# A change to a kernel

A Trainium2 kernel in Tile. Each change is traced through the code before it is run; then its result is given, and at the end why.

## The inputs

From the reference program:

~~~python
D_MODEL = 2048
BATCH = 1
SEQ = 512
DEPTH = 1
CHUNK = 64
D_RWKV = D_MODEL // 2
D_HGRN = D_MODEL - D_RWKV
RWKV_HEAD = 64
RWKV_HEADS = D_RWKV // RWKV_HEAD
DECAY_RANK = max(32, int(round(1.8 * D_RWKV ** 0.5 / 32)) * 32)
A_RANK = max(32, int(round(1.8 * D_RWKV ** 0.5 / 32)) * 32)
VRES_RANK = max(32, int(round(1.3 * D_RWKV ** 0.5 / 32)) * 32)
HGRN_EXPAND = 128
HGRN_HEADS = D_HGRN // HGRN_EXPAND
HGRN_HEAD_V = D_HGRN // HGRN_HEADS
RWKV_COLS = 4 * D_RWKV + DECAY_RANK + A_RANK
HGRN_COLS = 4 * D_HGRN
IN_COLS = RWKV_COLS + HGRN_COLS
ALPHA = (2 * DEPTH) ** 0.25
BETA = (8 * DEPTH) ** -0.25
LN_EPS = 1e-5
GN_EPS = 64e-5
RMS_EPS = 1e-5
LB_FLOOR = 1e-30
kernel_name = "rwkv7_hgrn2_parallel_deepnorm"
~~~

The reference program's inputs, by name, type and shape:

~~~text
x: float32 [1, 512, 2048]
w_in: float32 [1, 2048, 8320]
shift_mu: float32 [1, 4224]
w_decay0: float32 [1, 1024]
w_decay_up: float32 [1, 64, 1024]
a0: float32 [1, 1024]
a_up: float32 [1, 64, 1024]
k_k: float32 [1, 1024]
k_a: float32 [1, 1024]
r_k: float32 [1, 1024]
ln_x_w: float32 [1, 1024]
ln_x_b: float32 [1, 1024]
v_mix0: float32 [0, 1024]
v_mix_down: float32 [0, 1024, 32]
v_mix_up: float32 [0, 32, 1024]
lb_logits: float32 [1, 1024]
g_norm_w: float32 [1, 1024]
w_out: float32 [1, 2048, 2048]
ln_w: float32 [1, 2048]
ln_b: float32 [1, 2048]
~~~

## The kernel

This version passes the check below.

~~~python
import math
import concourse.bass as bass
import concourse.tile as tile
from concourse import mybir
from concourse._compat import with_exitstack
F32 = mybir.dt.float32
F32R = mybir.dt.float32r
U8 = mybir.dt.uint8
AF = mybir.ActivationFunctionType
ALU = mybir.AluOpType
AX = mybir.AxisListType
PSUM = bass.MemoryType.PSUM
P = 128
T = 512
D = 2048
KT = D // P
DR = 1024
NPAIR = 8
NHEAD = 8
C = 64
NCH = T // C
LEVELS = (1, 2, 4, 8, 16, 32, 64)
DECAY = math.exp(-0.5)
ALPHA = 2.0 ** 0.25
LN_EPS = 1e-5
GN_EPS = 64e-5
RMS_EPS = 1e-5
HALF = 1024
PC_MU, PC_W0, PC_A0, PC_KK, PC_KA, PC_RK, PC_GW, PC_GB, PC_LB, PC_HW, NPC = (
    0, 33, 41, 49, 57, 65, 73, 81, 89, 97, 105)
def _order():
    o = [("w", 0)]
    for g in range(NPAIR // 2):
        for p in (2 * g, 2 * g + 1):
            o += [("k", p), ("r", p), ("v", p)]
            if g:
                o.append(("z", p - 2))
        o += [("q", 2 * g), ("f", 2 * g), ("g", 2 * g), ("i", g)]
        o += [("q", 2 * g + 1), ("f", 2 * g + 1), ("g", 2 * g + 1)]
    return o + [("z", NPAIR - 2), ("z", NPAIR - 1)]
SETS = {AF.Sigmoid: ("sigmoid",), AF.Tanh: ("exp", "sigmoid"), AF.Exp: ("exp",)}
class Plan:
    AFTER = {"pe": 0.2, "act": 0.145, "dve": 0.13, "pool": 0.06, "dma": 0.0, None: 0.1}
    TO_PE = 0.12
    LEAD = 0.05
    SLACK = 0.6
    EARLY = 0.1
    def __init__(self, room):
        self.clock = {"pe": 0.0, "dve": 0.0, "act": 0.0, "pool": 0.0, "dma": 0.0}
        self.table = None
        self.queues = []
        self.ready, self.busy = {}, {}
        self.room = room
        self.slots = {tag: [(0, 0.0)] * n for tag, n in room.items()}
        self.count, self.used = 0, {}
    def start(self, e, op):
        t = 0.0
        for r in op.reads:
            t = max(t, self.seen(r, e))
        for w in op.writes:
            x, by = self.busy.get(w, (0.0, e))
            if e != "pe" or by is None:
                t = max(t, x if by == e else x + self.AFTER[by])
        return t
    def seen(self, name, e):
        x, by = self.ready.get(name, (-1.0, None))
        if by == e == "pe":
            return x
        return x + self.AFTER[by] + (self.TO_PE if e == "pe" else 0.0)
    def best(self, op):
        c = []
        for e, cost, f in op.ways:
            if op.table and self.table not in op.table:
                cost += 1.3
            r = self.start(e, op)
            s = max(r, self.clock[e])
            c.append((s + cost, s, r, e, f))
        return min(c, key=lambda x: x[0])
    def issue(self, op, way=None):
        end, s, r, e, f = way or self.best(op)
        if e=="pe" and s>self.clock["pe"]+0.01:
            import sys
            self.lead=getattr(self,"lead",0)+s-self.clock["pe"]
        f()
        if op.table and self.table not in op.table:
            self.table = op.table[0]
        self.clock[e] = end
        self.count += 1
        for x in op.reads + op.writes:
            self.used[x] = self.count
        for w in op.writes:
            self.ready[w] = (end, e)
            self.busy[w] = (end, e)
        for x in op.reads:
            if self.busy.get(x, (0.0, e))[0] <= end:
                self.busy[x] = (end, e)
    def fetched(self, tile, size):
        self.clock["dma"] = max(self.clock["dma"], self.clock["pe"]) + size * 128 / 360e3
        self.ready[tile.tensor.name] = (self.clock["dma"] + 2.0, "dma")
    def queue(self):
        self.queues.append([])
        return self.queues[-1]
    def add(self, queue, gen):
        queue.append([gen, None, False])
    def free(self, tag, n=1):
        return len(self.slots[tag]) >= n
    def step(self, th):
        now = self.clock["pe"]
        gen, item, held = th
        if not held:
            item = next(gen, StopIteration)
            if item is StopIteration:
                th[0] = None
                return True
            th[1:] = item, True
        if callable(item):
            if not item():
                return False
        else:
            way = self.best(item)
            end, s, r, e, f = way
            if e == "pe":
                if r > now + self.LEAD:
                    return False
            elif s > now + self.SLACK or r > max(self.clock[e], now) + self.EARLY:
                return False
            self.issue(item, way)
        th[2] = False
        return True
    def pump(self):
        moved = False
        for q in self.queues:
            while q and self.step(q[0]):
                moved = True
                if q[0][0] is None:
                    q.pop(0)
        return moved
    def until(self, test):
        idle = 0
        while not test():
            if self.pump():
                idle = 0
            else:
                self.clock["pe"] += 0.05
                import sys
                f=sys._getframe(1)
                kk=(f.f_code.co_name,f.f_lineno)
                self.idle=getattr(self,"idle",{})
                self.idle[kk]=self.idle.get(kk,0)+0.05
                idle += 1
                if idle > 4000:
                    raise RuntimeError("no thread can go on")
    def run(self, gen):
        for item in gen:
            if callable(item):
                self.until(item)
            else:
                self.issue(item)
class Op:
    def __init__(self, ways, reads, writes, table=None):
        def key(ap):
            return getattr(ap, "tensor", ap).name
        self.ways, self.table = ways, table
        self.reads, self.writes = [key(a) for a in reads], [key(a) for a in writes]
@with_exitstack
def mixer_kernel(ctx, tc, x_t, x_r, w_all, par, up, ln_wb, consts, hmask, out):
    nc = tc.nc
    pe, sc_e, dve, pool = nc.tensor, nc.scalar, nc.vector, nc.gpsimd
    cpool = ctx.enter_context(tc.tile_pool(name="cpool", bufs=1))
    spool = ctx.enter_context(tc.tile_pool(name="spool", bufs=1))
    ppool = ctx.enter_context(tc.tile_pool(name="ppool", bufs=1, space=PSUM))
    dpool = ctx.enter_context(tc.tile_pool(name="dpool", bufs=1, space=bass.MemoryType.DRAM))
    ctx.enter_context(tc.manual_schedule())
    def LOG(*a):
        print(f"{plan.clock['pe']:7.1f}", *a, "   free", {k:len(plan.slots[k]) for k in ("t","q4","big","inv","g","mix","main","acc")})
    uid = [0]
    def nm(s):
        uid[0] += 1
        return f"{s}{uid[0]}"
    PBUFS = {"main": 4, "acc": 2, "mix": 2}
    BUFS = {"t": 16, "q4": 6, "big": 1, "inv": 2, "ia": 1, "g": 4, "wr": 2, "wh": 3, "wl": 3, "pf": 1,
            "pc": 4, "up": 1, "uph": 1, "mv": 4, "rs": 8, "scan": 2, "sm": 2, "ksq": 2, "tot": 2}
    plan = Plan({**BUFS, **PBUFS})
    tags = {}
    def st(tag, shape, dt=F32):
        return spool.tile(shape, dt, tag=tag, name=nm(tag), bufs=BUFS[tag])
    def take(tag, shape=(P, T), dt=F32):
        if not plan.free(tag):
            raise RuntimeError(f"no room: {tag}")
        slot = min(plan.slots[tag])
        plan.slots[tag].remove(slot)
        if tag in PBUFS:
            t = ppool.tile(list(shape), dt, tag=tag, name=nm(tag), bufs=PBUFS[tag])
        else:
            t = st(tag, list(shape), dt)
        name = t.tensor.name
        plan.busy[name] = (slot[1], None)
        tags[name] = tag
        return t
    def drop(*tiles):
        for t in tiles:
            name = t.tensor.name
            plan.slots[tags.pop(name)].append((plan.used.get(name, plan.count), plan.busy[name][0]))
    def room(**need):
        return lambda: all(plan.free(tag, n) for tag, n in need.items())
    def has(S, *names):
        return lambda: all(n in S for n in names)
    def landed(*tiles):
        names = [getattr(t, "tensor", t).name for t in tiles]
        def test():
            now = plan.clock["pe"] + plan.LEAD
            if not plan.free("mix") or min(plan.slots["mix"])[1] + 0.15 > now:
                return False
            return all(n in plan.ready and plan.seen(n, "pe") <= now for n in names)
        return test
    def size(ap):
        n = 1
        for s in ap.shape[1:]:
            n *= s
        return n
    def mm(o, l, r, start=True, stop=True, **kw):
        n = max(size(l), size(r), 32) / 600.0
        return Op([("pe", n / 4 if r.dtype == F32R else n,
                    lambda: pe.matmul(o, l, r, start=start, stop=stop, **kw))], [l, r], [o])
    def tr(o, i):
        return Op([("pe", 0.11, lambda: pe.transpose(o, i, ident))], [i], [o])
    def act_way(o, i, f, scale=1.0, bias=0.0):
        cost = 0.1 + size(o) * 0.00083
        if f == AF.Copy:
            return "act", cost, lambda: sc_e.activation(o, i, f, scale=scale)
        return "act", cost, lambda: sc_e.activation(o, i, f, scale=scale, bias=bias)
    def act(o, i, f, scale=1.0, bias=0.0):
        return Op([act_way(o, i, f, scale, bias)], [i], [o], SETS.get(f))
    def dve_op(reads, o, f, n=None, per=0.00105):
        return Op([("dve", 0.08 + (n or size(o)) * per, f)], reads, [o])
    def tt(o, a, b, f=ALU.mult):
        return dve_op([a, b], o, lambda: dve.tensor_tensor(o, a, b, f))
    def ts(o, a, s1, s2, f1, f2=None):
        if f2 is None:
            return dve_op([a], o, lambda: dve.tensor_scalar(o, a, s1, None, f1), per=0.0008)
        return dve_op([a], o, lambda: dve.tensor_scalar(o, a, s1, s2, f1, f2), per=0.0008)
    def stt(o, a, s, b, f1, f2):
        return dve_op([a, b], o, lambda: dve.scalar_tensor_tensor(o, a, s, b, f1, f2))
    def red(o, i):
        return dve_op([i], o, lambda: dve.tensor_reduce(o, i, AX.X, ALU.add), size(i))
    def cpred(o, m, i):
        return dve_op([i], o, lambda: dve.copy_predicated(o, m, i))
    def dtr(o, i):
        return dve_op([i], o, lambda: dve.transpose(o, i))
    def dve_tt_way(o, a, b, f=ALU.mult):
        return "dve", 0.08 + size(o) * 0.00105, lambda: dve.tensor_tensor(o, a, b, f)
    def pool_tt_way(o, a, b, f=ALU.mult):
        return "pool", 0.1 + size(o) * 0.0022, lambda: pool.tensor_tensor(o, a, b, f)
    def pool_tt(o, a, b, f):
        return Op([pool_tt_way(o, a, b, f)], [a, b], [o])
    def rsqrt(o, i):
        return Op([("pool", 0.2 + size(o) * 0.166,
                    lambda: pool.tensor_tensor(o, i, mhalf[:, : size(o)], ALU.pow))], [i], [o])
    def memset(o, v):
        return Op([("pool", 0.1, lambda: pool.memset(o, v))], [], [o])
    def copy(o, i, scale=1.0):
        if scale != 1.0:
            f = lambda: dve.tensor_scalar(o, i, scale, None, ALU.mult)
        else:
            f = lambda: dve.tensor_copy(o, i)
        return Op([act_way(o, i, AF.Copy, scale), ("dve", 0.08 + size(o) * 0.00105, f)], [i], [o])
    splits = plan.queue()
    evacs = plan.queue()
    def split(hi, lo, raw):
        yield act(hi, raw, AF.Copy)
        yield tt(lo, raw, hi.bitcast(F32), ALU.subtract)
    def wide(tag):
        return spool.tile([P, T], F32R, tag=tag, name=nm(tag), bufs=KT)
    xh, xl = [wide("xh") for _ in range(KT)], [wide("xl") for _ in range(KT)]
    raws, parts = {}, {}
    nload = w_all.shape[0]
    QT = HALF // 2
    def load(j):
        if j < nload:
            raws[j] = st("wr", [P, HALF])
            nc.sync.dma_start(raws[j], w_all[j])
            plan.fetched(raws[j], 4 * HALF)
    def ready(i, tags=("wh", "wl")):
        if i < 2 * nload and i not in parts:
            parts[i] = tuple(st(t, [P, QT], F32R) for t in tags)
            def run():
                yield from split(*parts[i], raws[i // 2][:, i % 2 * QT : i % 2 * QT + QT])
                if i % 2:
                    load(i // 2 + 2)
            plan.add(splits, run())
    def three(ps, lh, ll, rh, rl, first, last):
        n = size(rh)
        for i, (l, r) in enumerate(((lh, rh), (lh, rl), (ll, rh))):
            plan.clock["pe"] += n / 2370.0
            pe.matmul(ps, l, r, start=first and i == 0, stop=last and i == 2)
            plan.pump()
        if last:
            plan.ready[ps.tensor.name] = plan.busy[ps.tensor.name] = (plan.clock["pe"], "pe")
    def by_now(t):
        n = t.tensor.name
        return n in plan.ready and plan.seen(n, "pe") <= plan.clock["pe"] + plan.LEAD
    def part(i, width):
        ready(i)
        hi, lo = parts[i]
        plan.until(lambda: by_now(lo))
        return (hi.rearrange("p (k c) -> p k c", c=width), lo.rearrange("p (k c) -> p k c", c=width))
    def main_ps(tags=("main",)):
        def test():
            now = plan.clock["pe"]
            return [t for t in tags if plan.free(t) and min(plan.slots[t])[1] + 0.15 <= now]
        plan.until(test)
        return take(min(test(), key=lambda t: min(plan.slots[t])[1]))
    def proj(u, hook=None):
        ps = main_ps()
        for j in range(4):
            if hook:
                hook(j)
            hi, lo = part(4 * u + j, P)
            for kk in range(4):
                if kk == 1:
                    ready(4 * u + j + 1)
                if kk == 2:
                    ready(4 * u + j + 2)
                k = 4 * j + kk
                three(ps, hi[:, kk], lo[:, kk], xh[k], xl[k], k == 0, k == KT - 1)
        return ps
    def rows(q, width, lh, ll, fin, order=range(KT), hook=None, tags=("main",), early=None):
        pss = []
        per = QT // width
        for j in range(KT // per):
            if hook:
                hook(j)
            hi, lo = part(q + j, width)
            for t in range(4):
                if j == 0:
                    pss.append(main_ps(tags)[:, :width])
                if early:
                    for i in early[j][t - 1 : t]:
                        ready(q + i, ("t", "t") if i in IN_T else ("wh", "wl"))
                elif 0 < t < 3:
                    ready(q + j + t)
                sl = slice(t * P, t * P + P)
                for kk in range(per):
                    n = j * per + kk
                    k = order[n]
                    three(pss[t], lh[k][:, sl], ll[k][:, sl], hi[:, kk], lo[:, kk], n == 0, n == KT - 1)
                if j == KT // per - 1:
                    fin(t, pss[t])
    nunit = [0]
    def unit(n=1):
        u = nunit[0]
        nunit[0] += n
        return u
    cst = cpool.tile([P, 4 * P + T], F32, tag="cst", name="cst")
    ident = cst[:, 0:P]
    ones_blk = cst[:, P : 2 * P]
    ones_all = cst[:, 2 * P : 3 * P]
    mask_r = cst[:, 3 * P : 4 * P]
    reset = cst[:, 4 * P : 4 * P + T]
    ones_r = cpool.tile([P, P], F32R, tag="ones_r", name="ones_r")
    hm = cpool.tile([P, 64 * len(LEVELS)], U8, tag="hm", name="hm")
    pr = cpool.tile([P, NPC], F32, tag="pr", name="pr")
    om = cpool.tile([P, 33], F32, tag="om", name="om")
    half = cpool.tile([P, 8, 8], F32, tag="half", name="half")
    mhalf = cpool.tile([P, 8], F32, tag="mhalf", name="mhalf")
    lw = cpool.tile([P, 6, 8], F32, tag="lw", name="lw")
    olb, lbm = lw[:, 4], lw[:, 5]
    HW0, HA0, HKA, HRK, HGW, HGB, HHW, HOKA = range(8)
    def hcol(i, p):
        return half[:, i, p : p + 1]
    def pcol(base, p):
        return pr[:, base + p : base + p + 1]
    def constants():
        raw = st("ksq", [P, T])[:, : 64 * len(LEVELS)]
        for t, a in ((pr, par), (cst, consts), (raw, hmask)):
            nc.sync.dma_start(t, a)
            plan.fetched(t, 4 * size(t))
        yield ts(om, pr[:, PC_MU : PC_MU + 33], -1.0, 1.0, ALU.mult, ALU.add)
        for i, c in enumerate((PC_W0, PC_A0, PC_KA, PC_RK, PC_GW, PC_GB, PC_HW)):
            yield ts(half[:, i], pr[:, c : c + 8], 0.5, None, ALU.mult)
        yield ts(half[:, HOKA], half[:, HKA], -1.0, 1.0, ALU.mult, ALU.add)
        yield memset(mhalf, -0.5)
        yield dve_op([raw], hm, lambda: dve.tensor_copy(hm, raw))
        yield act(ones_r, ones_blk, AF.Copy)
    def lower_bounds():
        l = pr[:, PC_LB : PC_LB + 8]
        yield tt(lw[:, 0], l, l, ALU.max)
        yield tt(lw[:, 1], l, lw[:, 0], ALU.subtract)
        yield act(lw[:, 1], lw[:, 1], AF.Exp)
        yield dve_op([lw], lw, lambda: dve.reciprocal(lw[:, 2], lw[:, 1]), 8)
        yield tt(lw[:, 2], lw[:, 2], lw[:, 1])
        yield tt(lw[:, 3], lw[:, 2], lw[:, 2], ALU.subtract)
        yield ts(lw[:, 4], lw[:, 3], -1.0, 1.0, ALU.mult, ALU.add)
        yield ts(lw[:, 5], lw[:, 3], 1e-30, None, ALU.max)
    def chunks(t):
        return t.rearrange("p (c s) -> p c s", s=C)
    RESERVE = 4
    def evac_room(n=1):
        return lambda: plan.free("t", n + RESERVE)
    def shift(ps, col, put):
        def run():
            yield evac_room()
            t = take("t")
            yield act(t, ps, AF.Identity, scale=om[:, col : col + 1])
            yield stt(t[:, 1:], ps[:, : T - 1], pcol(PC_MU, col), t[:, 1:], ALU.mult, ALU.add)
            drop(ps)
            put(t)
        plan.add(evacs, run())
    gated = [None] * KT
    SPILL = (0, 1, 2, 3, 4, 5, 8, 9, 10, 11, 12, 13)
    spill = dpool.tile([len(SPILL), P, T], F32, tag="spill", name="spill")
    def put_gated(k, g):
        gated[k] = g
        if k in SPILL:
            nc.gpsimd.dma_start(spill[SPILL.index(k)], g)
            drop(g)
    scores = {}
    def rwkv_prep(S, p):
        yield room(t=3, q4=2, up=1, uph=1, pf=1, rs=1, ksq=1)
        upw = take("up", [P, 2, P])
        nc.sync.dma_start(upw, up[p])
        plan.fetched(upw, 8 * P)
        ar = take("q4", [P, NCH, 2 * C])
        bk = take("q4", [P, NCH, 2 * C])
        a, sg, kx2 = take("t"), take("t"), take("t")
        uph = take("uph", [P, 2, P], F32R)
        yield act(uph, upw, AF.Copy)
        for i, own in enumerate((slice(64, 128), slice(0, 64))):
            yield tt(uph[own, i], upw[own, i], uph[own, i].bitcast(F32), ALU.subtract)
        drop(upw)
        yield has(W, "wa")
        LOG("prep", p)
        for i, (o, xs, own, h) in enumerate(((sg, wah, slice(0, 64), HW0), (a, aah, slice(64, 128), HA0))):
            yield landed(uph, xs, wal)
            ps = take("mix")
            yield mm(ps, uph[:, i], xs, stop=False)
            yield mm(ps, uph[own, i], wal[own], start=False)
            yield act(o, ps, AF.Tanh, scale=0.5, bias=hcol(h, p))
            drop(ps)
        drop(uph)
        yield Op([act_way(sg, sg, AF.Identity, bias=1.0),
                  ("dve", 0.08 + T * 0.0008, lambda: dve.tensor_scalar(sg, sg, 1.0, None, ALU.add))], [sg], [sg])
        yield Op([("dve", 1.15, lambda: dve.tensor_tensor_scan(sg, reset, sg, 0.0, ALU.mult, ALU.add))],
                 [sg], [sg])
        pf = take("pf", [P, NCH, C + 1])
        yield memset(pf[:, :, 0:1], 1.0)
        yield has(S, "k")
        k = S["k"]
        yield act(kx2, k, AF.Identity, scale=pcol(PC_KK, p))
        yield landed(kx2)
        pss = take("mix")
        for j in range(4):
            yield tr(pss[:, j * P : j * P + P], kx2[:, j * P : j * P + P])
        sq = take("ksq")
        yield act(sq, pss, AF.Square)
        drop(pss)
        rs = take("rs", [P, 8])
        yield red(rs, sq.rearrange("p (i f) -> p i f", f=64))
        yield ts(rs, rs, 1e-24, None, ALU.max)
        yield rsqrt(rs, rs)
        rn = sq
        yield act(pf[:, :, 1:], chunks(sg), AF.Exp, scale=-DECAY / 2)
        yield act(sg, sg, AF.Exp, scale=DECAY / 2)
        pinv = sg
        S["pc"] = pc = take("pc", [P, NCH])
        yield copy(pc, pf[:, :, C])
        yield copy(rn.rearrange("p (i f) -> p i f", f=64), rs[:, :, None].to_broadcast([P, 8, 64]))
        yield landed(rn)
        psn = take("mix")
        for j in range(4):
            yield tr(psn[:, j * P : j * P + P], rn[:, j * P : j * P + P])
        kap = kx2
        yield tt(kap, kap, psn)
        drop(psn, rs, sq)
        yield tt(ar[:, :, :C], chunks(kap), pf[:, :, :C])
        yield stt(kap, a, 1.0, kap, ALU.add, ALU.mult)
        yield stt(bk[:, :, :C], chunks(kap), 0.5, chunks(pinv), ALU.mult, ALU.mult)
        yield ts(a, a, hcol(HKA, p), hcol(HOKA, p), ALU.mult, ALU.add)
        yield tt(k, k, a)
        yield tt(bk[:, :, C:], chunks(k), chunks(pinv))
        drop(a, kap, pinv)
        o = S["ot"] = take("t")
        S["o"] = o.rearrange("p (j f) -> p j f", f=P)
        yield has(S, "r")
        r = S["r"]
        yield tt(ar[:, :, C:], chunks(r), pf[:, :, 1:])
        drop(pf)
        yield stt(r, r, hcol(HRK, p), k, ALU.mult, ALU.mult)
        drop(k)
        S["ar"], S["bk"] = ar, bk
        odd = p % 2
        if odd == 0:
            yield room(big=1)
            scores[p // 2] = take("big", [P, 32, P])
        sc = scores[p // 2]
        for c4 in range(0, NCH, 4):
            pss = []
            for h in range(2):
                hs = slice(h * 64, h * 64 + 64)
                yield landed(bk, ar)
                ps = take("mix")
                pss.append(ps)
                for c in range(c4, c4 + 4):
                    yield mm(ps[:, (c - c4) * P : (c - c4 + 1) * P], bk[hs, c], ar[hs, c])
            for h in range(2):
                i0 = odd * 16 + h * NCH + c4
                yield tt(sc[:, i0 : i0 + 4], pss[h].rearrange("p (i f) -> p i f", f=P),
                         mask_r[:, None, :].to_broadcast([P, 4, P]))
                drop(pss[h])
        S["scored"] = True
        LOG("scored", p)
        yield has(S, "v")
        yield room(ksq=2)
        rh, rl = (take("ksq", [P, T], F32R) for _ in range(2))
        yield from split(rh, rl, r)
        yield landed(rh, rl, S["v"])
        psb = take("mix")
        yield mm(psb, ones_r, rh, stop=False)
        yield mm(psb, ones_r, rl, start=False)
        drop(rh, rl)
        yield tt(r, psb, S["v"])
        drop(psb)
        S["bv"] = r
        LOG("prepdone",p)
    def rwkv_invert(sc):
        yield room(inv=2)
        a_i = take("inv", [64, 32, 32])
        tmp = take("inv", [64, HALF])
        for q in range(2):
            qs = slice(32 * q, 32 * q + 32)
            yield dtr(a_i[qs], sc[qs, :, qs].rearrange("p i t -> p t i"))
        yield memset(a_i.rearrange("p t s -> p (t s)")[:, ::33], 1.0)
        for i in range(1, 31):
            n = 31 - i
            w = tmp[:, : n * i].rearrange("p (t c) -> p t c", c=i)
            yield tt(w, a_i[:, i + 1 :, i, None].to_broadcast([64, n, i]),
                     a_i[:, i, None, :i].to_broadcast([64, n, i]))
            yield tt(a_i[:, i + 1 :, :i], a_i[:, i + 1 :, :i], w, ALU.add)
        t11 = tmp[0:32].rearrange("p (s i) -> p s i", i=32)
        yield dtr(t11, a_i[0:32].rearrange("p t s -> p s t"))
        for q in (1, 0):
            qs = slice(32 * q, 32 * q + 32)
            yield dtr(sc[qs, :, qs].rearrange("p i t -> p t i"), a_i[qs])
        drop(a_i)
        yt = tmp[32:64].rearrange("p (i f) -> p i f", f=32)
        for i0 in (0, 16):
            yield landed(sc, tmp)
            pt = take("mix")
            py = pt.rearrange("p (i f) -> p i f", f=32)
            for i in range(i0, i0 + 16):
                yield mm(py[32:64, i - i0], sc[0:32, i, 32:64], t11[:, :, i])
            yield copy(yt[:, i0 : i0 + 16], py[32:64])
            drop(pt)
        for i0 in (0, 16):
            yield landed(sc, tmp)
            pt = take("mix")
            px = pt.rearrange("p (i f) -> p i f", f=32)
            for i in range(i0, i0 + 16):
                yield mm(px[0:32, i - i0], yt[:, i], sc[32:64, i, 32:64])
            yield copy(sc[0:32, i0 : i0 + 16, 32:64], px[0:32])
            drop(pt)
        drop(tmp)
    hc = [slice(64 * h, 64 * h + 64) for h in range(2)]
    def rwkv_scan(S, half, sc):
        yield has(S, "v")
        yield room(scan=1)
        pc, ar, bk, v = S["pc"], S["ar"], S["bk"], S["v"]
        o_all = S["o"]
        own = take("scan", [P, 8, P])
        zs, bts, bds, rt = [own[:, i] for i in range(3)], [own[:, 3], own[:, 4]], [own[:, 5], own[:, 6]], own[0:64, 7]
        zt = {}
        def turn(c):
            if c % 2 == 0:
                yield landed(v)
                pv = take("mix")
                yield tr(pv[:, :P], v[:, c * C : (c + 2) * C])
                for j in range(2):
                    zt[c + j] = zs[(c + j) % 3]
                    yield copy(zt[c + j][64:128], pv[64 * j : 64 * j + 64, :P])
                drop(pv)
            yield landed(bk)
            pb = take("mix")
            yield tr(pb[:, :P], bk[:, c])
            yield copy(bts[c % 2], pb[:, :P])
            drop(pb)
        yield from turn(0)
        bd = None
        for c in range(NCH):
            inst = [half * 16 + h * NCH + c for h in range(2)]
            z, bt = zt[c], bts[c % 2]
            yield lambda: plan.free("acc")
            px = take("acc")
            if c > 0:
                yield mm(px[:, :P], ar[:, c], bd)
            for h in range(2):
                yield mm(px[0:64, hc[h]], sc[64:128, inst[h], 0:64], z[64:128, hc[h]],
                         start=(c == 0), skip_group_check=True)
            yield copy(rt, px[0:64, :P], scale=-1.0)
            if c < NCH - 1:
                bn = bds[c % 2]
                if c == 0:
                    yield memset(bds[0], 0.0)
                    yield memset(bds[1], 0.0)
                else:
                    yield act(bn, bd, AF.Copy, scale=pc[:, c : c + 1])
                yield from turn(c + 1)
            yield landed(rt)
            psa = take("mix")
            for h in range(2):
                yield mm(psa[0:64, hc[h]], sc[0:64, inst[h], 0:64], rt[:, hc[h]])
            yield copy(z[0:64], psa[0:64, :P])
            drop(psa)
            if c < NCH - 1:
                yield landed(z, bt)
                pd = take("mix")
                yield mm(pd[:, :P], bt, z)
            for h in range(2):
                yield mm(px[64:128, hc[h]], sc[:, inst[h], 64:128], z[:, hc[h]],
                         start=(c == 0), skip_group_check=True)
            if c < NCH - 1:
                for h in range(2):
                    yield stt(bn[hc[h], hc[h]], pd[hc[h], hc[h]], pc[hc[h], c : c + 1],
                              bn[hc[h], hc[h]], ALU.mult, ALU.add)
                drop(pd)
                bd = bn
            yield copy(o_all[64 * (c % 2) : 64 * (c % 2) + 64, c // 2], px[64:128, :P])
            drop(px)
        drop(ar, bk, own, pc, v)
    def rwkv_finish(S, p):
        o_all = S["o"]
        yield room(sm=1, ksq=1)
        og = o_all.rearrange("p j (h i) -> p (j h) i", i=64)
        sm = take("sm", [P, 3, 8])
        sq = take("ksq", [P, 8, 64])
        yield red(sm[:, 0], og)
        yield ts(sm[:, 0], sm[:, 0], 1.0 / 64, None, ALU.mult)
        yield tt(og, og, sm[:, 0, :, None].to_broadcast([P, 8, 64]), ALU.subtract)
        yield act(sq, og, AF.Square)
        yield red(sm[:, 1], sq)
        yield ts(sm[:, 1], sm[:, 1], 1.0 / 64, GN_EPS, ALU.mult, ALU.add)
        yield rsqrt(sm[:, 2], sm[:, 1])
        yield tt(og, og, sm[:, 2, :, None].to_broadcast([P, 8, 64]))
        drop(sm, sq)
        yield has(S, "z", "bv")
        yield room(g=1, ksq=1)
        g = take("g")
        sz = take("ksq")
        z = S["z"]
        yield landed(o_all)
        po = take("mix")
        for j in range(4):
            yield tr(po[:, j * P : j * P + P], o_all[:, j])
        yield act(sz, z, AF.Tanh, scale=0.5)
        yield stt(g, po, hcol(HGW, p), S["bv"], ALU.mult, ALU.add)
        drop(po)
        yield stt(z, sz, 1.0, z, ALU.add, ALU.mult)
        yield stt(g, g, hcol(HGB, p), z, ALU.add, ALU.mult)
        drop(z, S["bv"], S["ot"], sz)
        put_gated(p, g)
        LOG("finish", p)
    def rwkv_group(SS, grp):
        yield lambda: all("scored" in S for S in SS)
        sc = scores[grp]
        LOG("invert", grp)
        yield from rwkv_invert(sc)
        LOG("scan",grp)
        done = []
        def run(S, half):
            yield from rwkv_scan(S, half, sc)
            done.append(half)
            LOG("scanned", grp, half)
            if len(done) == 2:
                drop(sc)
            plan.add(finishes, rwkv_finish(S, 2 * grp + half))
        for half in range(2):
            plan.add(scans[half], run(SS[half], half))
    def tiles(t):
        return t.rearrange("p (c t) -> p c t", t=P)
    def hgrn_head(S, h):
        yield has(S, "f", "q")
        yield room(t=1, q4=2, tot=2)
        q, f, k = S["q"], S["f"], S["k"]
        LOG("headstart", h)
        dt_ = take("t")
        dg = tiles(dt_)
        of = take("q4", [P, 6, P])
        qq = take("q4", [P, 4, 192])
        tots = [take("tot", [P, 256]) for _ in range(2)]
        yield copy(qq[:, :, :P], tiles(q))
        yield tt(q, q, f)
        yield copy(qq[:, :, P:], q.rearrange("p (c j two) -> p c j two", c=4, two=2)[:, :, :, 1])
        for c2 in range(2):
            yield landed(k, qq)
            pt = take("mix")
            ps = pt[:, :384].rearrange("p (c t) -> p c t", t=192)
            for c in range(2):
                cc = 2 * c2 + c
                yield mm(ps[:, c], k[:, cc * P : cc * P + P], qq[:, cc])
            d2 = dg[:, 2 * c2 : 2 * c2 + 2]
            yield tt(d2, ps[:, :, :P], ident[:, None, :].to_broadcast([P, 2, P]))
            yield cpred(d2.rearrange("p c (j two) -> p c j two", two=2)[:, :, :, 1],
                        hm[:, None, 0:64].to_broadcast([P, 2, 64]), ps[:, :, P:])
            drop(pt)
        drop(qq)
        tot = f
        for m, w in enumerate((2, 4, 8, 16, 32, 64, 128, 256)):
            hw = w // 2
            nb = T // w
            qv = q.rearrange("p (b two w) -> p b two w", two=2, w=hw)
            kv = k.rearrange("p (b two w) -> p b two w", two=2, w=hw)
            tv = tot[:, : T // hw].rearrange("p (b two) -> p b two", two=2)
            yield tt(qv[:, :, 1], qv[:, :, 1], tv[:, :, 0:1].to_broadcast([P, nb, hw]))
            yield tt(kv[:, :, 0], kv[:, :, 0], tv[:, :, 1:2].to_broadcast([P, nb, hw]))
            if w < 256:
                nt = tots[m % 2]
                yield tt(nt[:, :nb], tv[:, :, 0], tv[:, :, 1])
                tot = nt
            yield landed(q, k)
            ps = take("mix")
            if w <= 64:
                n = P - w
                for c in range(4):
                    yield mm(ps[:n, c * 64 : c * 64 + 64], k[:, c * P : c * P + n],
                             q[:, c * P : c * P + P].rearrange("p (b two w) -> p b two w", two=2, w=w)[:, :, 1])
                yield cpred(
                    dg.rearrange("p c (b two w) -> p c b two w", two=2, w=w)[:n, :, :, 1],
                    hm[:n, (m + 1) * 64 : (m + 2) * 64].rearrange("p (b w) -> p b w", w=w)[
                        :, None].to_broadcast([n, 4, 64 // w, w]),
                    ps[:n, :256].rearrange("p (c b w) -> p c b w", c=4, w=w))
            elif w == 128:
                for j in range(2):
                    yield mm(ps[:, j * P : j * P + P], k[:, 2 * j * P : 2 * j * P + P],
                             q[:, (2 * j + 1) * P : (2 * j + 2) * P])
                yield copy(of[:, 0:6:5], ps[:, : 2 * P].rearrange("p (j t) -> p j t", t=P))
            else:
                for j in range(2):
                    yield mm(ps[:, j * 256 : j * 256 + 256], k[:, j * P : j * P + P], q[:, 256:512])
                yield copy(of[:, 1:5], tiles(ps))
            drop(ps)
        drop(k, f, *tots)
        yield has(S, "i")
        yield room(g=1, rs=1)
        i_all = S["i"]
        hs = slice(h % 2 * P, h % 2 * P + P)
        yield landed(i_all, of, dg)
        po = take("mix")
        off = {(0, 1): 0, (0, 2): 1, (0, 3): 2, (1, 2): 3, (1, 3): 4, (2, 3): 5}
        for t in range(4):
            for s in range(t + 1):
                yield mm(po[:, t * P : t * P + P], dg[:, t] if s == t else of[:, off[(s, t)]],
                         i_all[:, s, hs], start=(s == 0), stop=(s == t))
        o2, g = q, take("g")
        yield act(o2, po, AF.Square)
        rs = take("rs", [P, 8])[:, :4]
        yield red(rs, tiles(o2))
        yield ts(rs, rs, 1.0 / P, 4.0 * RMS_EPS, ALU.mult, ALU.add)
        yield rsqrt(rs, rs)
        yield tt(tiles(o2), tiles(po), rs[:, :, None].to_broadcast([P, 4, P]))
        drop(po, of, dt_, rs)
        S["used"]()
        yield landed(o2)
        pn = take("mix")
        for j in range(4):
            yield tr(pn[:, j * P : j * P + P], o2[:, j * P : j * P + P])
        yield has(S, "g")
        yield stt(g, pn, hcol(HHW, h), S["g"], ALU.mult, ALU.mult)
        drop(S["g"], pn, o2)
        put_gated(8 + h, g)
        LOG("head", h)
    def silu2(ps, put):
        def run():
            yield evac_room()
            t = take("t")
            yield act(t, ps, AF.Tanh, scale=0.5)
            yield stt(t, t, 1.0, ps, ALU.add, ALU.mult)
            drop(ps)
            put(t)
        plan.add(evacs, run())
    def gates(ps, h, put):
        def run():
            yield evac_room(2)
            f, k = take("t"), take("t")
            yield act(f, ps, AF.Sigmoid)
            yield act(k, ps, AF.Sigmoid, scale=-1.0)
            drop(ps)
            yield ts(f, f, olb[:, h : h + 1], lbm[:, h : h + 1], ALU.mult, ALU.add)
            yield ts(k, k, olb[:, h : h + 1], None, ALU.mult)
            put(f, k)
        plan.add(evacs, run())
    scans = [plan.queue(), plan.queue()]
    groups, finishes, preps = plan.queue(), plan.queue(), plan.queue()
    heads = plan.queue()
    u0, u1 = unit(), unit()
    zero = take("q4", [P, T])
    pool.memset(zero, 0.0)
    warm = take("mix")
    for _ in range(3):
        pe.matmul(warm, zero[:, :P], zero)
    plan.clock["pe"] = 5.0
    plan.busy[warm.tensor.name] = (5.0, "pe")
    drop(zero, warm)
    def first(q, tag):
        if q >= 4:
            raw = take("g")
        elif q % 2 == 0:
            raws[q // 2] = st("wr", [P, HALF])
            raw = raws[q // 2][:, :QT]
        else:
            raw = raws[q // 2][:, QT:]
        nc.sync.dma_start(raw, w_all[q // 2, :, q % 2 * QT : q % 2 * QT + QT])
        plan.fetched(raw, 4 * QT)
        def run():
            parts[q] = tuple(st(t, [P, QT], F32R) for t in ((tag, tag) if tag else ("wh", "wl")))
            yield from split(*parts[q], raw)
            if q >= 4:
                drop(raw)
            elif q % 2:
                load(2 * u1 + 2 + q // 2)
        return run
    def token(k):
        raw = take("t")
        nc.sync.dma_start(raw, x_t[:, k])
        plan.fetched(raw, 4 * T)
        def run():
            yield from split(xh[k], xl[k], raw)
            drop(raw)
        return run
    plan.clock["dma"] = 0.7
    arrive = []
    def fetch(k):
        if k % 4 == 0:
            w0, w1 = first(4 * u0 + k // 4, None), first(4 * u1 + k // 4, "q4")
        x = token(k)
        arrive.append([w0, x, w1] if k % 4 == 0 else [x])
    for k in range(12):
        fetch(k)
    ps0, ps1 = main_ps(), main_ps()
    queued = 0
    for k in range(KT):
        while queued < min(k + 5, KT):
            for run in arrive[queued]:
                plan.add(splits, run())
            queued += 1
        if 2 <= k < 6:
            plan.until(room(t=1))
            fetch(k + 10)
        if k == 6:
            plan.add(evacs, constants())
        if k >= 13:
            ready(4 * u1 + k - 9)
        qs = (4 * u0 + k // 4, 4 * u1 + k // 4)
        plan.until(lambda: by_now(xl[k]) and all(q in parts and by_now(parts[q][1]) for q in qs))
        for ps, q in zip((ps0, ps1), qs):
            hi, lo = (a.rearrange("p (k c) -> p k c", c=P) for a in parts[q])
            three(ps, hi[:, k % 4], lo[:, k % 4], xh[k], xl[k], k == 0, k == KT - 1)
    wah, aah, wal = (cpool.tile([P, T], F32R, tag=n, name=n) for n in ("wah", "aah", "wal"))
    W = {}
    def put_wa(t):
        def run():
            f = take("t")
            lo, hi = slice(0, 64), slice(64, 128)
            yield act(f[lo], t[lo], AF.Tanh)
            yield act(f[hi], t[lo], AF.Tanh)
            yield act(wah, f, AF.Copy)
            yield tt(wal[lo], f[lo], wah[lo].bitcast(F32), ALU.subtract)
            yield copy(t[lo], t[hi])
            yield act(aah, t, AF.Copy)
            yield tt(wal[hi], t[hi], aah[hi].bitcast(F32), ALU.subtract)
            drop(t, f)
            W["wa"] = True
            yield from lower_bounds()
        plan.add(evacs, run())
    shift(ps0, 32, put_wa)
    gh, gl = [None] * KT, [None] * KT
    korder = list(range(6)) + list(range(8, 14)) + [14, 6, 15, 7]
    asked, whole = [], []
    def reload(n):
        while len(asked) < min(n, KT):
            k = korder[len(asked)]
            asked.append(k)
            if k in SPILL:
                plan.until(lambda: gated[k] is not None and plan.free("t", 1))
                gated[k] = take("t")
                nc.sync.dma_start(gated[k], spill[SPILL.index(k)])
                plan.fetched(gated[k], 4 * T)
    def split_gated(n):
        while len(whole) < min(n, KT):
            k = korder[len(whole)]
            reload(len(whole) + 5)
            plan.until(lambda: gated[k] is not None)
            gh[k], gl[k] = wide("xh"), wide("xl")
            plan.run(split(gh[k], gl[k], gated[k]))
            drop(gated[k])
            whole.append(k)
    def begin_out(j):
        reload(4)
        if j:
            split_gated(j)
    col0 = {"r": 0, "k": 8, "v": 16, "z": 24}
    SS = [{} for p in range(NPAIR)]
    HS = [{} for _ in range(NHEAD)]
    for name, j in _order()[1:]:
        if name == "i":
            ia = []
            def used(ia=ia):
                ia.append(None)
                if len(ia) == 3:
                    drop(ia[0])
            def fin(t, ps, ia=ia, j=j, used=used):
                def run():
                    if t == 0:
                        yield room(ia=1)
                        ia.append(take("ia", [P, 4, 2 * P]))
                    yield copy(ia[0][:, t], ps)
                    drop(ps)
                    if t == 3:
                        for S in HS[2 * j : 2 * j + 2]:
                            S.update(i=ia[0], used=used)
                plan.add(evacs, run())
            rows(4 * unit(2), 2 * P, xh, xl, fin)
            continue
        if name == "k":
            plan.add(preps, rwkv_prep(SS[j], j))
            if j % 2 == 1:
                plan.add(groups, rwkv_group(SS[j - 1 : j + 1], j // 2))
        if name == "q":
            plan.add(heads, hgrn_head(HS[j], j))
        LOG("          proj",name,j)
        if (name, j) == ("k", 0):
            ps = ps1
        else:
            ps = proj(unit(), begin_out if (name, j) == ("z", NPAIR - 1) else None)
        if name in col0:
            shift(ps, col0[name] + j, lambda t, S=SS[j], n=name: S.__setitem__(n, t))
        elif name == "f":
            gates(ps, j, lambda f, k, S=HS[j]: S.update(f=f, k=k))
        else:
            silu2(ps, lambda t, S=HS[j], n=name: S.__setitem__(n, t))
    earlies, norms = plan.queue(), plan.queue()
    stats = cpool.tile([P, 4, 5, 6], F32, tag="stats", name="stats")
    ys = [[None] * 4 for _ in range(4)]
    yt = []
    lnw = []
    POOL_COLS = (768, 768, 768, 576)
    blocks = [(0, 512), (512, 512), (1024, 512), (1536, 256), (1792, 256)]
    def row_out(t, b, ps, xr, last=True):
        c0, n = blocks[b]
        d, o = c0 // T, c0 % T
        if o == 0:
            ys[t][d] = yt[4 * t + d]
        y = ys[t][d][:, o : o + n]
        def run():
            yield stt(y, xr[:, o : o + n], ALPHA, ps, ALU.mult, ALU.add)
            drop(ps)
            if last:
                drop(xr)
        def rest():
            yield Op([("dve", 0.07 + n * 0.00105, lambda: dve.bn_stats(stats[:, t, b], y))], [y], [stats])
            c = max(c0, POOL_COLS[t])
            if c < c0 + n:
                yw, w = ys[t][d][:, c - d * T : o + n], lnw[0][:, 0, c : c0 + n]
                yield Op([dve_tt_way(yw, yw, w), pool_tt_way(yw, yw, w)], [yw, w], [yw])
        plan.add(evacs, run())
        plan.add(norms, rest())
    def residual(t, c0, n):
        xr = take("g")
        nc.sync.dma_start(xr, x_r[t, :, c0 : c0 + n])
        plan.fetched(xr, 4 * n)
        return xr
    xrs = {}
    def fin(t, ps, b):
        c0, n = blocks[b]
        if b == 0 and t == 0:
            for i in range(8):
                y2 = take("q4" if i < 6 else "inv", [P, 2, T])
                yt.extend((y2[:, 0], y2[:, 1]))
        row_out(t, b, ps, xrs[t], n == T)
    def ahead(j, b):
        if b == 0:
            split_gated(j + 2)
            if j == 8:
                plan.until(room(big=1))
                lnw.append(take("big", [P, 2, D]))
                nc.sync.dma_start(lnw[0], ln_wb[None].to_broadcast([P, 2, D]))
                plan.fetched(lnw[0], 8 * D)
        c0, n = blocks[b]
        t = j - (KT // 2 if n == T else 0) - 3
        if 0 <= t < 4:
            plan.until(room(g=1))
            xrs[t] = residual(t, c0, T)
    IN_T = (3, 4, 8, 9, 10, 11, 12, 13)
    early = ((2, 3, 4), (5,), (6,), (7, 8), (9, 10), (11, 12), (13, 14), (15,))
    for b in range(4):
        w = blocks[b][1]
        rows(4 * unit(w // P), w, gh, gl, lambda t, ps, b=b: fin(t, ps, b), korder, lambda j, b=b: ahead(j, b),
             ("main", "acc", "mix") if b else ("main",), early if b == 3 else None)
    last = 4 * unit(2)
    for t in range(4):
        sl = slice(t * P, t * P + P)
        ps = main_ps(("main", "acc", "mix"))[:, :256]
        for n, k in enumerate(korder):
            hi, lo = part(last + n // 2, 256)
            three(ps, gh[k][:, sl], gl[k][:, sl], hi[:, n % 2], lo[:, n % 2], n == 0, n == KT - 1)
        row_out(t, 4, ps, xrs[t])
        def finish(t=t):
            mv, rs = take("mv", [P, 4]), take("rs", [P, 1])
            yield Op([("dve", 0.1, lambda: dve.bn_aggr(mv[:, 0:2], stats[:, t]))], [stats], [mv])
            yield ts(mv[:, 1:2], mv[:, 1:2], LN_EPS, None, ALU.add)
            yield rsqrt(rs, mv[:, 1:2])
            yield ts(mv[:, 2:3], mv[:, 0:1], -1.0, None, ALU.mult)
            def columns(c0, c1):
                y = ys[t][c0 // T][:, c0 % T : (c1 - 1) % T + 1]
                return y, lnw[0][:, 0, c0:c1], lnw[0][:, 1, c0:c1], out[t * P : t * P + P, c0:c1]
            def early():
                yield ts(mv[:, 3:4], mv[:, 2:3], rs, None, ALU.mult)
                for c0, c1 in ((0, T), (T, POOL_COLS[t])):
                    y, w, b, o = columns(c0, c1)
                    yield act(y, y, AF.Identity, scale=rs, bias=mv[:, 3:4])
                    yield pool_tt(y, y, w, ALU.mult)
                    yield pool_tt(y, y, b, ALU.add)
                    nc.sync.dma_start(o, y)
            plan.add(earlies, early())
            for c0, c1 in ((POOL_COLS[t], 2 * T), (2 * T, 3 * T), (3 * T, 4 * T)):
                y, w, b, o = columns(c0, c1)
                yield stt(y, w, mv[:, 2:3], y, ALU.mult, ALU.add)
                yield stt(y, y, rs, b, ALU.mult, ALU.add)
                nc.scalar.dma_start(o, y)
        plan.add(norms, finish())
    plan.until(lambda: not any(plan.queues))
    for k_ in sorted(plan.idle,key=lambda k:-plan.idle[k]): print("IDLE",k_,round(plan.idle[k_],1))
    print("CLOCK",plan.clock)
def _layout(inputs):
    import numpy as np
    f = {k: np.asarray(v) for k, v in inputs.items()}
    x = f["x"][0]
    x_t = np.ascontiguousarray(x.T.reshape(KT, P, T).transpose(1, 0, 2))
    x_r = np.ascontiguousarray(x.reshape(4, P, D))
    w, wo = f["w_in"][0], f["w_out"][0]
    hg = 4 * DR + P
    units = []
    def cols(m, c0, n, per):
        a = m[:, c0 : c0 + n].reshape(KT // per, per, P, n).transpose(0, 2, 1, 3)
        units.append(a.reshape(KT // per, P, per * n))
    first = {"w": 4 * DR, "r": 0, "k": DR, "v": 2 * DR, "z": 3 * DR,
             "q": hg, "f": hg + DR, "i": hg + 2 * DR, "g": hg + 3 * DR}
    for name, j in _order():
        n = 2 * P if name == "i" else P
        cols(w, first[name] + j * n, n, HALF // n)
    k_order = list(range(6)) + list(range(8, 14)) + [14, 6, 15, 7]
    wo = wo.reshape(KT, P, D)[k_order].reshape(D, D)
    for d in range(3):
        cols(wo, d * T, T, 2)
    for d in (1536, 1792):
        cols(wo, d, 256, 4)
    w_all = np.concatenate(units, 0)
    def ch(a):
        return a.reshape(-1, P).T
    par = np.concatenate(
        [ch(f["shift_mu"][0])]
        + [ch(f[n][0]) for n in ("w_decay0", "a0", "k_k", "k_a", "r_k", "ln_x_w", "ln_x_b",
                                 "lb_logits", "g_norm_w")], 1)
    wu, au = (f[n][0].reshape(64, NPAIR, P).transpose(1, 0, 2) for n in ("w_decay_up", "a_up"))
    up = np.stack([np.concatenate([a, a], 1) for a in (wu, au)], 2)
    ln_wb = np.stack([f["ln_w"][0], f["ln_b"][0]], 0)
    e = np.arange(P)
    ident = np.eye(P, dtype=np.float32)
    blk = e[:, None] // 64 == e[None, :] // 64
    s, t = e[:, None] % 64, e[None, :] % 64
    strict = (s < t).astype(np.float32)
    m = np.where(e[None, :] < 64, np.where(e[:, None] < 64, -strict, strict), (s <= t))
    reset = np.tile(np.arange(T) % C != 0, (P, 1))
    consts = np.concatenate([ident, blk, np.ones((P, P)), m, reset], 1).astype(np.float32)
    hm = []
    for b in LEVELS:
        odd = e.reshape(-1, 2, b)[:, 1].reshape(-1)
        hm.append((e[:, None] // b == odd[None, :] // b - 1).astype(np.float32))
    hm = np.concatenate(hm, 1)
    arrs = dict(x_t=x_t, x_r=x_r, w_all=w_all, par=par, up=up, ln_wb=ln_wb, consts=consts, hmask=hm)
    return {k: np.ascontiguousarray(v) for k, v in arrs.items()}
def kernel(**inputs):
    import numpy as np
    import concourse.bacc as bacc
    from concourse.bass_utils import run_bass_kernel_spmd
    arrays = _layout(inputs)
    nc = bacc.Bacc("TRN2", target_bir_lowering=False, num_devices=1)
    args = [
        nc.dram_tensor(n, a.shape, mybir.dt.from_np(a.dtype), kind="ExternalInput").ap()
        for n, a in arrays.items()
    ]
    out = nc.dram_tensor("out", (T, D), F32, kind="ExternalOutput").ap()
    with tile.TileContext(nc) as tc:
        mixer_kernel(tc, *args, out)
    r = run_bass_kernel_spmd(nc, [arrays], core_ids=[0])
    return np.asarray(r.results[0]["out"]).reshape(1, T, D)
~~~

## The check

Each version is built for the chip and then run in the instruction-level simulator with its race detector on. The run must end, and the outputs must be finite and agree with the reference within bounds. A version can fail by a data race, a semaphore race, a deadlock, NaN or inf, wrong values, a read of memory that it has not written, or a refusal by the build. The simulator fills memory that was never written with NaN and refuses most reads of bytes that still belong to an earlier tile. Tile gives a tile its slot at its first write; tiles of one tag take their slots in the order in which the code first writes them, while other ready work may be reordered; a deadlock over slots is found when the kernel is built.

## Change 1, to the kernel above

~~~diff
--- before.py
+++ after.py
@@ -936,7 +936,7 @@
             gates(ps, j, lambda f, k, S=HS[j]: S.update(f=f, k=k))
         else:
             silu2(ps, lambda t, S=HS[j], n=name: S.__setitem__(n, t))
-    earlies, norms = plan.queue(), plan.queue()
+    sums, earlies, norms = plan.queue(), plan.queue(), plan.queue()
     stats = cpool.tile([P, 4, 5, 6], F32, tag="stats", name="stats")
     ys = [[None] * 4 for _ in range(4)]
     yt = []
@@ -961,7 +961,7 @@
                 yw, w = ys[t][d][:, c - d * T : o + n], lnw[0][:, 0, c : c0 + n]
                 yield Op([dve_tt_way(yw, yw, w), pool_tt_way(yw, yw, w)], [yw, w], [yw])
         plan.add(evacs, run())
-        plan.add(norms, rest())
+        plan.add(sums, rest())
     def residual(t, c0, n):
         xr = take("g")
         nc.sync.dma_start(xr, x_r[t, :, c0 : c0 + n])
@@ -1006,26 +1006,29 @@
             mv, rs = take("mv", [P, 4]), take("rs", [P, 1])
             yield Op([("dve", 0.1, lambda: dve.bn_aggr(mv[:, 0:2], stats[:, t]))], [stats], [mv])
             yield ts(mv[:, 1:2], mv[:, 1:2], LN_EPS, None, ALU.add)
+            yield ts(mv[:, 2:3], mv[:, 0:1], -1.0, None, ALU.mult)
             yield rsqrt(rs, mv[:, 1:2])
-            yield ts(mv[:, 2:3], mv[:, 0:1], -1.0, None, ALU.mult)
             def columns(c0, c1):
                 y = ys[t][c0 // T][:, c0 % T : (c1 - 1) % T + 1]
                 return y, lnw[0][:, 0, c0:c1], lnw[0][:, 1, c0:c1], out[t * P : t * P + P, c0:c1]
             def early():
-                yield ts(mv[:, 3:4], mv[:, 2:3], rs, None, ALU.mult)
+                yield pool_tt(mv[:, 3:4], mv[:, 2:3], rs, ALU.mult)
                 for c0, c1 in ((0, T), (T, POOL_COLS[t])):
                     y, w, b, o = columns(c0, c1)
                     yield act(y, y, AF.Identity, scale=rs, bias=mv[:, 3:4])
                     yield pool_tt(y, y, w, ALU.mult)
                     yield pool_tt(y, y, b, ALU.add)
                     nc.sync.dma_start(o, y)
+            def late():
+                cols = [columns(*c) for c in ((POOL_COLS[t], 2 * T), (2 * T, 3 * T), (3 * T, 4 * T))]
+                for y, w, b, o in cols:
+                    yield stt(y, w, mv[:, 2:3], y, ALU.mult, ALU.add)
+                for y, w, b, o in cols:
+                    yield stt(y, y, rs, b, ALU.mult, ALU.add)
+                    nc.scalar.dma_start(o, y)
             plan.add(earlies, early())
-            for c0, c1 in ((POOL_COLS[t], 2 * T), (2 * T, 3 * T), (3 * T, 4 * T)):
-                y, w, b, o = columns(c0, c1)
-                yield stt(y, w, mv[:, 2:3], y, ALU.mult, ALU.add)
-                yield stt(y, y, rs, b, ALU.mult, ALU.add)
-                nc.scalar.dma_start(o, y)
-        plan.add(norms, finish())
+            plan.add(norms, late())
+        plan.add(sums, finish())
     plan.until(lambda: not any(plan.queues))
     for k_ in sorted(plan.idle,key=lambda k:-plan.idle[k]): print("IDLE",k_,round(plan.idle[k_],1))
     print("CLOCK",plan.clock)
~~~

### Trace

1. The diff, in order:
   - A new queue `sums` is created before `earlies` and `norms`, after `evacs` and all the others.
   - `rest()` (`bn_stats` into `stats[:, t, b]`, then `y*w` on late columns) moves from `norms` to `sums`.
   - In `finish`, the negated mean `mv[:, 2:3]` is computed before `rsqrt`.
   - `mv[:, 3:4]` moves from VectorE to GpSimd.
   - The last three column ranges move into `late()` as two loops, queued on `norms`. `finish` itself goes on `sums`.
   - No tag, shape or PSUM bank changes.

2. `mv` operands. `mv[:, 2:3]` reads `mv[:, 0:1]`, which `bn_aggr` wrote. Adding `LN_EPS` touches only column 1. `rsqrt` reads column 1 through `mhalf[:, :1]`. The reorder changes no value.

3. `pool_tt(mv[:, 3:4], mv[:, 2:3], rs, ALU.mult)`: all operands are [128,1] fp32 in SBUF, so GpSimd's lack of PSUM access does not matter. Each partition is read by the core that owns it, and `early` is queued only after `rsqrt` was emitted. Tile orders the VectorE producer of column 2 and the ScalarE consumer of column 3. This closes.

4. `late()` values. For t=0 the ranges are 768:1024, 1024:1536 and 1536:2048. The first loop forms y = w*(-mean) + y, where y already holds y*w from `rest`. The second forms y*rs + b. Each range sees both in order, and `o` is stored after its own second instruction is emitted. `stt` binds its arguments when called, so the loop variables cause no late-binding fault. For t=3, `POOL_COLS` is 576, giving a 448-column first range inside d=1. Columns 576:1024 got y*w in `rest` at b=1. The arithmetic holds.

5. Lifetime of `early` and `late` on one tile. Early covers 0:768 and late 768:1024 of the same pair tile, which are disjoint bytes. Any issue order gives the same result.

6. Question: does anything force the evacuation that writes y to be emitted before `bn_stats` reads it? `row_out` adds `run()` to `evacs` and `rest()` to another queue. `Plan.start` uses `ready` by tile name. A pair tile already has an entry from earlier columns, and a missing name gives -1. Neither makes `bn_stats` wait for an unissued `stt`. The order depends only on `pump` trying `evacs` first and on that step succeeding. If `evacs` is refused, `pump` goes on to later queues.

7. Refusal test for the evacuation: `r > max(self.clock[e], now) + self.EARLY`. With T0 the PE clock at the row's last matmul, `ready` is T0 and `AFTER["pe"]` is 0.2, so r = T0+0.2.
   - First block, n=512: the next `three` adds 512/2370 = 0.216 before it pumps, so now+0.1 = T0+0.316. It is accepted.
   - Last block, t=0..2, n=256: the next `three` adds 0.108, so the limit is T0+0.208. It is accepted, narrowly, and the evacuation goes first.
   - If VectorE's clock is beyond now+0.6, the evacuation and `bn_stats` are both refused. No inversion arises there.

8. Last trip, t=3, b=4. After `row_out(3, 4, ...)` and the queueing of `finish`, no `three` follows. The code enters `plan.until(lambda: not any(plan.queues))`, whose first `pump` has now = T0. The evacuation needs T0+0.2 <= max(VectorE clock, T0)+0.1, so it is refused if VectorE's modelled clock is below T0+0.1.

9. What heads the other queue at that moment? Before the change, `norms` is one FIFO. `finish(2)`, with its six wide instructions, stands ahead of `rest(3,4)`. After the change, `finish(2)` in `sums` is only `bn_aggr`, two small `ts` and `rsqrt`. One row takes 48*0.108 = 5.18 µs, and these need roughly 2 µs. So `rest(3,4)` heads `sums` at T0.

10. Is VectorE's clock below T0+0.1? Counted from the end of row 2:
    - Evacuation ends near 0.55, `bn_stats` 1.02, multiply 1.37, `bn_aggr` 1.47, the two `ts` 1.89.
    - The first loop of `late(2)` costs 0.35+0.62+0.62 = 1.58, so it ends near 3.6 if nothing of `late(1)`, which stands ahead of it in `norms`, is left by then.
    - The second loop starts with the pair tile for columns 0:1024. Its name is the one `early(2)` writes through ScalarE and GpSimd: 0.52 for the activation, then pool work of 1.23, 1.23, 0.66 and 0.66, about 3.8 in all.
    - That chain starts near 2.5 and ends near 7. Each issued pool instruction moves `ready` of the name forward, so the second-loop `stt` is refused by its own `r` test.
    - The other two stand behind it in the same generator.
    
    VectorE's clock therefore rests near 3.6 to 4.5 while T0 is at 5.18. Unhindered, the second loop would end near 5.2, still about the threshold.

11. Follow the pump at T0. The evacuation of t=3, b=4 is refused and stays held. `sums` takes `rest(3,4)`: `bn_stats` has r from an old write of the tile and s <= now+0.6, so `f()` emits it. It reads y = `ys[3][3][:, 256:512]`, columns 1792:2048. The only writer of those bytes is the held `stt`. The b=3 writer covered only `[:, 0:256]` of that half.

12. Whose bytes are these? For i=7, `yt` came from `take("inv", [P, 2, T])`, in a slot that the triangular-inverse tiles used. The new tile's columns 1792:2048 have no write in program order, so Tile has no producer to wait on. The bytes are old inverse data or never written. The `y*w` after it would be misplaced too, and the evacuation would later overwrite y with an unscaled row.

13. Weighing: arithmetic, engine legality and lifetimes close. The exposed point is the final pump, where a FIFO position used to keep `rest(3,4)` behind the wide work of row 2. The timing is estimated by hand, but the shared-name wait leaves a margin of more than half a microsecond. The fault is fixed when the program is traced, and the first thing met is a read of y bytes before their write. Wrong values would be the consequence only if that read were let through. The forecast is a failed check by such a read.

Verdict before the run: it reads memory that it has not written, or goes out of bounds (chance of passing: 17 in 100).

### Result

The version read memory that it had not written, or went out of bounds.

~~~text
RuntimeError: Attempt to read data for sbuf tensor inv1643_9381 (id: 1110) accessed memory that's potentially conflicting with
  - inv1274_7318 (line 186, id: 859)
~~~

## Trying a fix

Steps 6, 8, 11 and 12 found this fault. `inv1643_9381` (id 1110) is likely a row-3 output tile; `inv1274_7318` (line 186, id 859) is the earlier tile whose bytes remain. A repair must make `rest()` wait for its own evacuation, at every block.

~~~diff
--- before.py
+++ after.py
@@ -950,10 +950,13 @@
             ys[t][d] = yt[4 * t + d]
         y = ys[t][d][:, o : o + n]
+        written = []
         def run():
             yield stt(y, xr[:, o : o + n], ALPHA, ps, ALU.mult, ALU.add)
+            written.append(True)
             drop(ps)
             if last:
                 drop(xr)
         def rest():
+            yield lambda: written
             yield Op([("dve", 0.07 + n * 0.00105, lambda: dve.bn_stats(stats[:, t, b], y))], [y], [stats])
             c = max(c0, POOL_COLS[t])
~~~

`written` is filled only after the evacuation `stt` has been emitted, so `bn_stats` and the multiply always follow it in program order. The evacuation waits on nothing in `sums`, so the gate adds no cycle; `finish`, `early` and `late` stay behind `rest`. No tile or slot is added. The remaining risk is a second fault from the new queue order or the GpSimd multiply, and the code shows none. Chance of passing: 93 in 100.

The patched version passed the check.

The passing run confirms that the gate removes the read and that no second fault was hidden behind it. It does not confirm the block, and the patched version was not run on a chip. The patch cures the fault: `rest()` now waits for its own `stt` to be emitted. It adds no other order, since `evacs` already keeps the evacuations in sequence, and it gives up no part of the change. The code shows no other place to mend.

## Why change 1 failed

The rule that decides the case comes from the check: the simulator refuses most reads of bytes that still belong to an earlier tile. Tile orders a reader only after writes that come earlier in program order, and this `stt` came later.

Before the change, the wide work of `finish(2)` stood ahead of the last `rest()` in `norms`, which likely left the evacuation time to be emitted first. That was timing, not a dependency.

A chip would be harmed (not run). By the code, the emitted program takes row statistics from stale bytes, and in block 4, if the multiply is emitted first as well, the evacuation then overwrites the `y*w` product.

The trace in hindsight. Steps 6, 8 and 11 decided it.

The message settles step 12's doubt, "old inverse data or never written", only in part: some of the bytes still belonged to an earlier `inv` tile, but those tiles have 64 partitions and the output tile has 128.

Step 10 is a hand estimate that no printed clock confirms. Its chain, "0.52 for the activation, then pool work", leaves out the second activation, 0.1 + 256*0.00083 = 0.31. It also does not settle whether `earlies`, pumped before `norms`, delays the first loop of `late(2)`. A delay that lasts past T0 would leave VectorE's clock lower and favour the refusal, but an instruction that started shortly before T0 could lift the clock past T0+0.1.

Step 11's choice of block 4 is likely; the message pins only row 3, and the patched version gates all blocks, so its pass does not single one out.

To carry over. When work moves to another queue of a build-time scheduler that tracks readiness per tile name, check that each reader is held back until its writer is issued. A FIFO position or a modelled clock that kept them in order before is no dependency.
